# A change to a kernel

A Trainium2 kernel in raw Bass. Each change is traced through the code before it is run; then its result is given, and at the end why.

## The inputs

From the reference program:

~~~python
D_MODEL = 1024
BATCH = 1
SEQ = 256
DEPTH = 1
N_ATTN_HEADS = 8
SUB_HEAD_DIM = 64
V_HEAD_DIM = 2 * SUB_HEAD_DIM
ATTN_WIDTH = N_ATTN_HEADS * V_HEAD_DIM
ROPE_THETA = 10000.0
Q_BLOCK = 128
LAMBDA_BASE = 0.8
LAMBDA_AMP = 0.6
LAMBDA_RATE = 0.3
LRU_WIDTH = 1024
LRU_BLOCKS = 8
LRU_BLOCK_DIM = LRU_WIDTH // LRU_BLOCKS
CONV_WIDTH = 4
CONV_PAD_LEFT = (CONV_WIDTH - 1) // 2
CONV_PAD_RIGHT = CONV_WIDTH - 1 - CONV_PAD_LEFT
LRU_C = 8.0
N_DIRECTIONS = 2
N_GATED_BRANCHES = 2
PROJ_WIDTH = 3 * ATTN_WIDTH + 2 * LRU_WIDTH + N_GATED_BRANCHES * D_MODEL
SPLIT_POINTS = (ATTN_WIDTH, 2 * ATTN_WIDTH, 3 * ATTN_WIDTH,
                3 * ATTN_WIDTH + LRU_WIDTH, 3 * ATTN_WIDTH + 2 * LRU_WIDTH)
N_GROUPS = 4
EXPERTS_PER_GROUP = 4
N_EXPERTS = N_GROUPS * EXPERTS_PER_GROUP
TOP_K_IN_GROUP = 2
EXPERT_HIDDEN = 512
TOKEN_BLOCK = 128
RMS_EPS = 1e-6
DEPTH_2 = 2
HEAD_DIM = 64
N_HEADS = 4
BRANCH_WIDTH = N_HEADS * HEAD_DIM
N_BRANCHES = 4
MLA_Q_RANK = 192
MLA_V_DIM = 64
def setup_inputs(seed=0):
    out = dict(first_inputs(seed))
    for name, value in second_inputs(seed + 1).items():
        if name != "x":
            out[name + "_2"] = value
    return out
def setup_inputs(seed=0):
    import zlib
    import numpy as np
    out = dict(_drawn_inputs(seed))
    spreads = {}
    factors = {'q_norm_gain': 4.316,
     'k_norm_gain': 2.798,
     'lambda_k2': 5.161,
     'lru_ba': 8.0,
     'lru_bi': 5.261,
     'b_group_router': 4.428,
     'b_expert_router': 3.267,
     'mla_q_norm_2': 8.0,
     'mla_kv_norm_2': 8.0,
     'nsa_pos_2': 4.771,
     'nsa_b1_2': 8.0,
     'nsa_b2_2': 8.0,
     'b_merge_2': 8.0}
    for name, (base, spread) in spreads.items():
        noise = np.random.default_rng([zlib.crc32(name.encode()), seed]).standard_normal(out[name].shape)
        drawn = base * np.exp(spread * noise) if base else spread * noise
        out[name] = __import__('jax').numpy.asarray(drawn.astype(out[name].dtype))
    for name, factor in factors.items():
        out[name] = (out[name] * factor).astype(out[name].dtype)
    return out
~~~

## The kernel

This version passes the check below. Parts that the changes do not touch are left out, as marked.

~~~python
import math
from contextlib import ExitStack
import numpy as np
import concourse.bass as bass
from concourse import mybir
P = 128
SEQ = 256
NT = SEQ // P
D = 1024
NC = D // P
PROJ = 7168
HEADS = 8
SUB = 64
VD = 2 * SUB
# ... lines 15 to 19 left out
LAYERS = 2
PROJ2 = 3564
H2 = 4
HD = 64
BW = H2 * HD
MQ, MKV, MN, MR = 192, 128, 64, 32
# ... lines 26 to 34 left out
AQ, AK, AV, AG = 0, 256, 512, 768
BCQ, BCKV, BKPE, BG = 1024, 1216, 1344, 1376
CQ, CKC, CKS, CVS, CKW, CVW, CGT, CG = 1632, 1888, 2016, 2080, 2144, 2208, 2272, 2284
DQ, DK, DV, DG = 2540, 2796, 3052, 3308
# ... lines 39 to 48 left out
    at, table = 0, {}
# ... lines 50 to 61 left out
    def __init__(self, eng, sem, base=0):
        self.eng, self.sem, self.base, self.n = eng, sem, base, 0
# ... lines 64 to 70 left out
def two_blocks(nc, w, out, dbg=None):
# ... lines 72 to 74 left out
    with ctx:
        def sb(name, shape, dt=f32):
            return ctx.enter_context(nc.sbuf_tensor(name, shape, dt))
        def sem(name):
            return ctx.enter_context(nc.semaphore(name))
# ... lines 80 to 83 left out
        act_hi = sb("act_high", [P, NC, SEQ], f32r)
        act_lo = sb("act_low", [P, NC, SEQ], f32r)
        with nc.sbuf_tensor("mid_scratch", [P, 2 * SLOT], f32) as mid_scratch:
            pass
        mid_hi = sb("mid_high", [P, NC, SEQ], f32r)
        mid_lo = sb("mid_low", [P, NC, SEQ], f32r)
        x_tm = sb("x_tokens", [P, NT, D])
        par = sb("params", [P, N_PARAMS])
        tiny = sb("tiny", [P, 264])
# ... lines 93 to 98 stand in the diff
        fetch_i = sb("fetched_pairs", [P, 4], mybir.dt.int32)
        with nc.sbuf_tensor("arena", [P, 12 * SLOT], f32) as arena:
            pass
        with ExitStack() as overlay:
# ... lines 103 to 107 left out
            picked = [[over(f"picked_{half}{b}", SLOT)[:, :].rearrange("p (c t) -> p c t", c=NC)
                       for half in ("high", "low")] for b in range(2)]
        with ExitStack() as overlay:
# ... lines 111 to 116 stand in the diff
            return arena[:, n * SLOT:(n + k) * SLOT]
        def fm(n):
            return slot(n).rearrange("p (c t) -> p c t", c=NC)
# ... lines 120 to 124 left out
        def lpar(name, a=0, b=None):
            at, n = LAYER_PARAMS[name]
            return layer_par[:, at + a:at + (n if b is None else b)]
        def bank(b, n=1):
            return psum[:, b * 512:(b + n) * 512]
        ident = prm("ident")
# ... lines 131 to 139 left out
        tile_used = sem("tile_used")
        block_free = [sem(f"block_free{p}") for p in range(2)]
# ... lines 142 to 166 left out
        mid_hi_ready = sem("mid_high_ready")
# ... lines 168 to 185 left out
        merged_ready = sem("merged_ready")
# ... lines 187 to 189 left out
        layer_par_in = sem("layer_vectors_in")
        mask_in, layer_in, gain_in = sem("masks_in"), sem("layer_params_in"), sem("gain_in")
        l_act_own, l_dve_own = sem("layer_act_own"), sem("layer_dve_own")
        prep_pe = sem("prepared_pe")
        keys_doubled = sem("keys_doubled")
# ... lines 195 to 201 stand in the diff
        l_exp = sem("l_exp")
        l_turned = sem("l_turned")
# ... lines 204 to 216 left out
        ordered = sem("experts_ordered")
# ... lines 218 to 237 left out
        def k_major(m, k0, c0, n=512):
# ... lines 239 to 244 left out
        L_TILES, RING_FROM, RING_TO = 40, 32, 16
# ... lines 246 to 248 left out
        T_LRUO = len(tiles)
# ... lines 250 to 255 left out
        T_MOE = len(tiles)
        tiles += [(None, 512)] * (6 * EXPERTS)
        T_LAYERS = len(tiles)
# ... lines 259 to 280 left out
        SMALL_AT, at = [], T_MOE + 32
# ... lines 282 to 313 left out
        def chunk_at(k, n):
            at = 1024 * (k // 2) + k % 2 * n
            return slice(at, at + n)
        def pair(g):
            return bank(2 * (g % 2), 2)
        block = ctx.enter_context(nc.Block())
        def halves_of(n, r=0):
            return 2 * n + r * 2
        def split_halves(n, r=0):
            return halves_of(n - sum(unsplit(i) for i in range(n)), r - 2 * (r // L_TILES))
        def load_tile(sp, i, r=0, source=None):
            before = i - RAW_SLOTS if r else max(earlier_in_slot(i), default=None)
            if before is not None and unsplit(before):
                sp.wait_ge(tile_used, halves_of(before + 1, r))
# ... lines 328 to 357 left out
        xn = tm(11)
# ... lines 359 to 376 left out
        def turn_rows_pe(pe, k, src, t):
            pe.wait_ge(src_ready, 2 * k + t + 1)
            if t == 0:
                pe.wait_ge(turned_lo, 4 * k)
            for c in range(NC):
                last = pe.transpose(rows_bank(c, t), src[:, t, c * P:(c + 1) * P], ident)
                if c % 4 == 3:
                    last.then_inc(turned, 1)
# ... lines 385 to 433 left out
        def half_used(last, k):
            if k % 2:
                last.then_inc(tile_used, 1)
        def block_start(pe, g, rb=0):
            if g >= 2:
                pe.wait_ge(block_free[g % 2], g // 2 + rb)
        def token_tile(pe, i, g, h, a_hi, a_lo, r=0, rb=0, halves=2, k0=0, k1=4):
            n = tiles[i][1]
            if h == 0 and k0 == 0:
                block_start(pe, g, rb)
            for k in range(k0, k1):
                half_ready(pe, i, k, r)
                for t in range(NT):
                    for q, (a, b) in enumerate(passes(a_hi, a_lo, i)):
                        last = pe.matmul(pair(g)[:, t * 512:t * 512 + n], a[:, 4 * h + k, t * P:(t + 1) * P],
                                         b[:, chunk_at(k, n)], start=(h == 0 and k == 0 and q == 0),
                                         stop=(h == halves - 1 and k == 3 and q == 2))
                half_used(last, k)
        def token_rows(pe, i, g, h, t, a_hi, a_lo, r=0, rb=0, halves=2, c0=0, turn=None, rows=None, between=None):
            n = tiles[i][1]
            if h == 0 and rows is not None:
                pe.wait_ge(x_rows, rows + t)
# ... lines 456 to 487 left out
        def first_feature_tile(pe, i, g, a_hi, a_lo, turn):
            block_start(pe, g)
            def some(k, qs):
                for s in range(4):
                    for q in qs:
                        a, b = passes(a_hi, a_lo, i)[q]
                        last = pe.matmul(pair(g)[:, s * SEQ:(s + 1) * SEQ], b[:, k * 512 + s * P:k * 512 + (s + 1) * P],
                                         a[:, k, :], start=(k == 0 and q == 0 and s % 2 == 0), stop=False,
                                         skip_group_check=True)
# ... lines 497 to 508 left out
        def feature_tile(pe, i, g, h, a_hi, a_lo, r=0, rb=0, k0=0, k1=4):
            if h == 0 and k0 == 0:
                block_start(pe, g, rb)
            for k in range(k0, k1):
                half_ready(pe, i, k, r)
                for s in range(4):
                    for q, (a, b) in enumerate(passes(a_hi, a_lo, i)):
                        last = pe.matmul(pair(g)[:, s * SEQ:(s + 1) * SEQ], b[:, k * 512 + s * P:k * 512 + (s + 1) * P],
                                         a[:, 4 * h + k, :], start=(h == 0 and k == 0 and q == 0 and s % 2 == 0),
                                         stop=(h == 1 and k == 3 and q == 2), skip_group_check=True)
                half_used(last, k)
# ... lines 520 to 541 left out
        h_fm = [fm(5), squared.rearrange("p (c t) -> p c t", c=NC)]
        def a_probs(g):
# ... lines 544 to 553 stand in the diff
                    last = token_rows(pe, i0 + 2 + j, g0 + j, 1, t, a_hi, a_lo, r, rb,
                                      between=turn_next if (t, j) == (1, 1) else None)
                if t == 0:
                    last.then_inc(out_rows, 1)
# ... lines 558 to 562 left out
        def free_both(dve, count):
            dve.wait_ge(x_rows, count)
            for p in range(2):
                dve.nop().then_inc(block_free[p], 1)
# ... lines 567 to 569 left out
        def first_pe(pe):
# ... lines 571 to 600 left out
            def fill(n):
                for _ in range(n):
# ... lines 603 to 605 left out
                    a_hi, a_lo = (act_hi, act_lo) if i < T_LRUO else (mid_hi, mid_lo)
# ... lines 607 to 620 left out
            def scores(g):
# ... lines 622 to 626 left out
                for hh in range(2):
                    for c in range(2):
                        rows = slice(c * SUB, (c + 1) * SUB)
# ... lines 630 to 670 left out
            out_tiles(pe, T_OUT, T_OUT // 2, mid_hi, mid_lo, lambda h: pe.wait_ge(mid_lo_ready, 2 + h))
        def first_act(act):
# ... lines 673 to 715 left out
            def sigmoids(d):
                if d:
                    act.wait_ge(lru_scan, 1)
                for c in range(NC):
                    act.wait_ge(lru_mm, d * NC + c + 1)
                    for m, (dst, b) in enumerate(((r_fm, "ba"), (i_fm, "bi"))):
                        nc.scalar.activation(dst[:, c, :], bank(4 + c % 4)[:, m * SEQ:(m + 1) * SEQ], ACT.Sigmoid,
                                             bias=prm(b, d * NC + c, d * NC + c + 1)).then_inc(lru_sig, 1)
# ... lines 724 to 764 left out
            for n in range(8):
# ... lines 766 to 771 left out
                nc.scalar.activation(dst, bank(4 + n % 4).rearrange("p (h t) -> p h t", h=2), ACT.Copy,
                                     scale=(SUB ** -0.5 if n < 4 else 1.0)).then_inc(qk_copied, 1)
# ... lines 774 to 792 left out
            for g in range(GA):
# ... lines 794 to 797 left out
                for s in range(4):
                    nc.scalar.activation(p[:, s, :], bank(4, 2)[:, s * SEQ:(s + 1) * SEQ], ACT.Exp,
                                         bias=a_nb[:, s:s + 1], accum_out=a_sum[:, 4 * (g % 2) + s:4 * (g % 2) + s + 1])\
# ... lines 801 to 821 left out
            for part in range(2):
                act.wait_ge(merged_ready, part + 1)
                cs4 = slice(4 * part, 4 * part + 4)
# ... lines 825 to 828 left out
        def first_dve(dve):
# ... lines 830 to 886 left out
            for m in range(2):
                a, b = prm("lam", 2 * m * SUB, (2 * m + 1) * SUB), prm("lam", (2 * m + 1) * SUB, (2 * m + 2) * SUB)
                own.done(dve.tensor_tensor_reduce(out=slot(0)[:, 512 + m * SUB:512 + (m + 1) * SUB], in0=a, in1=b,
                                                  scale=1.0, scalar=0.0, op0=ALU.mult, op1=ALU.add,
# ... lines 891 to 997 left out
            def head_scale(t):
# ... lines 999 to 1002 left out
                rows = o_tm[:, t, :].rearrange("p (m n) -> p m n", n=VD)
# ... lines 1004 to 1045 left out
            def merged_low(part):
                dve.wait_ge(mid_hi_ready, 2 + part)
                cs4 = slice(4 * part, 4 * part + 4)
# ... lines 1049 to 1548 left out
        def first_hidden_low(dve, half):
            dve.wait_ge(hid_hi, half + 1)
            rows = slice(2 * half, 2 * half + 2)
# ... lines 1552 to 1691 left out
        def pair_places(dve, own, q):
# ... lines 1693 to 1701 left out
            to = place_i[:, these[0]:these[0] + k]
# ... lines 1703 to 1731 left out
        def moe_dve(dve, own):
# ... lines 1733 to 1813 left out
            dve.wait_ge(block_free[(DB_DOWN[DENSE - 1] + 1) % 2], (DB_DOWN[DENSE - 1] + 1) // 2 + 1)
# ... lines 1815 to 1826 left out
            dve.wait_ge(tile_used, halves_of(D_DOWN[DENSE][1] + 1))
# ... lines 1828 to 1880 left out
        def moe_pool(pool):
            pool.wait_ge(merged_ready, 2)
# ... lines 1883 to 1895 left out
            for i in range(SPARSE):
# ... lines 1897 to 1906 left out
                if i < MEDIUM:
                    to, rows, n = pairs[:, :], y_stage[i % 2], 2 * SEQ
                else:
                    to, rows, n = pairs[:, :].rearrange("r (h n) -> (r h) n", h=2), y_stage[i % 2][:, 0:512], 4 * SEQ
# ... lines 1911 to 1917 left out
        L_BLOCKS = 28
        W_GATE, W_CMP, W_OUT = 14, 23, 36
# ... lines 1920 to 1923 left out
        TB, BB = T_LAYERS, T_MOE // 2 + 16
        def gate_tile(n):
            return n + (W_GATE if n < GATES_FIRST else W_CMP + 2 - GATES_FIRST if n < GATES_LAST else
                        W_CMP + 4 - GATES_FIRST)
        def gate_block(b):
            return b + (8 if b < 5 else 9 if b < 6 else 14)
        def branch_block(half, br):
            return 16 + 2 * half + br if br < 2 else 20 + 2 * half + br
        def ahead(n):
            return 3 if n + 3 < RING_TO or n >= RING_FROM - 2 else 4 if n in (W_CMP - 2, W_CMP - 1) else 2
# ... lines 1934 to 1939 stand in the diff
            at = (2 * br + cc if br < 2 else cc) * SEQ
            return pair(BB + B_TURN[br // 3 * 3])[:, at:at + SEQ]
        KINDS = ["A", "D", "B", "cmp", "slc", "win"]
# ... lines 1943 to 1945 left out
        ROUNDS = [t + 1 if kind != "cmp" else 1 for kind, t in GROUPS_L]
        FIRST_ROUND = [sum(ROUNDS[:g]) for g in range(NG + 1)]
        NR = FIRST_ROUND[NG]
        G = [gate_tile(n) for n in range(16)]
        AHEAD = [[(5, 0, 4)], [(6, 2, 4)], [(13, 0, 4)], [(G[0], 2, 4)], [(G[5], 0, 4)], [(G[6], 2, 4)],
                 [("turn", 0, 1), (G[10], 0, 3)], [(G[11], 0, 2)], [("turn", 3), ("branch", 0, 0)], [("branch", 1, 0)],
# ... lines 1952 to 1958 stand in the diff
        kTs = arena[:, 7168:8192].rearrange("p (h t) -> p h t", h=4)
        gates = slot(4, 4)
# ... lines 1961 to 1988 left out
        def keys_of(kind, t, h, half=0):
# ... lines 1990 to 2006 left out
        def layer_pe(pe, l):
            r, rb = l * L_TILES, l * (L_BLOCKS // 2)
# ... lines 2009 to 2011 left out
            for t in range(NT):
                for i in range(2):
                    token_rows(pe, TB + i, BB, i, t, act_hi, act_lo, r, rb, turn=k, rows=3 + 2 * l,
                               between=(lambda: turn_rows_pe(pe, k, xn, 1)) if (t, i) == (0, 1) else None)
            for i in range(2, EARLY_A):
                token_tile(pe, TB + i, BB + i // 2, i % 2, act_hi, act_lo, r, rb)
            def evicted(g):
                pe.wait_ge(block_free[(BB + g) % 2], (BB + g) // 2 + 1 + rb)
            def filler(i, k0=0, k1=4):
                if i < W_GATE:
# ... lines 2022 to 2028 stand in the diff
                elif what == "branch":
                    branch_product(*parts)
# ... lines 2031 to 2039 left out
            def prepare(kind):
                if kind in ("A", "D"):
# ... lines 2042 to 2052 left out
                    turn_heads(6, heads(kk, P, 2), P).then_inc(prep_pe, 1)
# ... lines 2054 to 2061 left out
                elif kind == "B":
# ... lines 2063 to 2070 left out
                    last.then_inc(prep_pe, 1)
# ... lines 2072 to 2082 left out
                    last.then_inc(prep_pe, 1)
# ... lines 2084 to 2089 left out
                    last.then_inc(prep_pe, 1)
# ... lines 2091 to 2093 left out
                elif kind == "cmp":
# ... lines 2095 to 2102 left out
                    last.then_inc(prep_pe, 1)
                    filler(G[8])
                    pe.wait_ge(prep_dve, 7 + l * 8)
                    for pos in range(CMP_BLOCK):
# ... lines 2107 to 2112 left out
                        if n == 15:
                            last.then_inc(tile_used, 2)
# ... lines 2115 to 2117 left out
                    pe.matmul(bank(5)[:, 0:2 * NCP], hid_tm, fold, start=True, stop=True).then_inc(prep_pe, 1)
# ... lines 2119 to 2123 left out
                    pe.matmul(bank(7)[0:NCP, 0:HD], hidT[:, 1, :], lpar("w2", HD, 2 * HD), start=True, stop=True)\
                        .then_inc(prep_pe, 1)
# ... lines 2126 to 2128 left out
            def scores(g):
# ... lines 2130 to 2132 left out
                if kind in STACKED:
                    for p in range(2):
                        for z in range(2):
                            rows, h = slice(z * HD, (z + 1) * HD), 2 * z + p
# ... lines 2137 to 2145 left out
            def turn_branches(*brs):
                if brs[0] == 2:
                    pe.wait_ge(l_out, NG + l * NG)
                else:
                    pe.wait_ge(l_out, 6 + l * NG)
                    block_start(pe, BB + B_TURN[brs[0]], rb)
                for b in brs:
                    for cc in range(2):
                        for t in range(NT):
# ... lines 2155 to 2176 stand in the diff
                    if kind != "A":
                        prepare(kind)
# ... lines 2179 to 2212 left out
                                             values_of(kind, kt, h), start=(kt == 0), stop=(kt == kts - 1))
                    last.then_inc(l_pv, 1)
# ... lines 2215 to 2225 stand in the diff
            k = l * 2 + 3
            def feed(n, parts=(0, 1)):
                high(act, TB + n + ahead(n), r, parts)
            def evict(g):
                n = tiles[TB + 2 * g][1]
                j = COLUMN_BLOCKS[g]
                act.wait_ge(tile_used, halves_of(TB + 2 * g + 2, r))
                src = pair(BB + g).rearrange("p (t n) -> p t n", t=NT)[:, :, 0:n]
                nc.scalar.activation(proj[:, :, 512 * j:512 * j + n], src, ACT.Copy)\
                    .then_inc(block_free[(BB + g) % 2], 1)
            def evicted(g):
                act.wait_ge(block_free[(BB + g) % 2], (BB + g) // 2 + 1 + rb)
# ... lines 2238 to 2255 stand in the diff
            norm_act(act, l + 2, 0)
            high(act, TB + min(l, 1), r)
            act.wait_ge(layer_par_in, 16 + l * 16)
            turn_rows_act(act, k, act_hi, NGAIN, 0)
            if l == 0:
                high(act, TB + 1, r)
# ... lines 2262 to 2265 left out
            def take_queries(kind, n, b=4):
                act.wait_ge(prep_pe, n + l * 8)
                w_ = rows_of(kind)
                if kind in STACKED:
                    return nc.scalar.activation(qTs[:, 0:2, :], bank(b).rearrange("p (h t) -> p h t", h=2), ACT.Copy,
                                                scale=float(HD) ** -0.5)
# ... lines 2272 to 2283 left out
            feed(1)
            evict(0)
# ... lines 2286 to 2291 stand in the diff
            feed(4)
            def prepare(kind):
# ... lines 2294 to 2304 left out
                elif kind == "B":
                    high(act, TB + gate_tile(2) + 2, r, (0,))
                    act.wait_ge(prep_pe, 3 + l * 8)
                    cT = slot(6)[:, 0:768].rearrange("p (k t) -> p k t", k=3)
                    nc.scalar.activation(cT[:, 0, :], bank(4)[:, 0:SEQ], ACT.Copy, scale=lpar("mqg", 0, 1))
                    nc.scalar.activation(cT[0:MQ - P, 1, :], bank(4)[0:MQ - P, SEQ:2 * SEQ], ACT.Copy,
                                         scale=lpar("mqg", 1, 2)[0:MQ - P])
# ... lines 2312 to 2314 left out
                    act.wait_ge(prep_pe, 4 + l * 8)
                    nc.scalar.activation(proj[:, :, 0:384], bank(6, 2).rearrange("p (t n) -> p t n", t=NT)[:, :, 0:384],
                                         ACT.Copy).then_inc(prep_act, 1)
# ... lines 2318 to 2320 left out
                    nc.scalar.activation(y_tm[:, :, 512:768].rearrange("p t (h n) -> p t h n", h=4),
                                         kv[:, :, :, MN:MN + HD], ACT.Copy).then_inc(prep_act, 1)
# ... lines 2323 to 2325 left out
                elif kind == "cmp":
                    take_queries(kind, 6, 5)
                    nc.scalar.activation(kTs[:, 0:2, :], bank(7).rearrange("p (h t) -> p h t", h=2),
                                         ACT.Copy).then_inc(prep_act, 1)
                    feed_gate(8)
                    act.wait_ge(tile_used, halves_of(TB + W_CMP + 2, r))
                    nc.scalar.activation(hid_tm, bank(4)[:, 0:CMP_HID], ACT.Copy).then_inc(prep_act, 1)
                    act.wait_ge(prep_pe, 7 + l * 8)
# ... lines 2334 to 2337 left out
                    act.wait_ge(prep_pe, 8 + l * 8)
# ... lines 2339 to 2342 left out
            def logs(g):
# ... lines 2344 to 2352 left out
                nc.scalar.activation(p, p, ACT.Ln, bias=1.0).then_inc(l_logs, 1)
# ... lines 2354 to 2365 left out
            def copies(g, rd):
# ... lines 2367 to 2371 left out
                nc.scalar.activation(pTs[0:keys, :], bank(6)[0:keys, :], ACT.Copy).then_inc(l_copied, 1)
# ... lines 2373 to 2400 left out
            half_tanh(1, BG).then_inc(gates_ready, 1)
            squares()
# ... lines 2403 to 2409 stand in the diff
            feed_gate(1)
            for g, (kind, t) in enumerate(GROUPS_L):
# ... lines 2412 to 2433 left out
                if kind == "win":
                    if t == 0:
                        g = BB + branch_block(1, 1)
                        act.wait_ge(block_free[g % 2], g // 2 + 1 + rb)
                        high(act, TB + RING_FROM, r)
                    feed_gate(12 + t)
            feed_gate(14)
# ... lines 2441 to 2449 stand in the diff
            merged_high(1)
            feed(W_OUT)
            if l + 1 < LAYERS:
                high(act, TB, r + L_TILES)
            return own
        def layer_dve(dve, l):
            own = Own(dve, l_dve_own, l * OWN_DVE)
            r, rb = l * L_TILES, l * (L_BLOCKS // 2)
            k = l * 2 + 3
            def feed(n, parts=(0, 1)):
                low(dve, TB + n + ahead(n), r, parts)
# ... lines 2461 to 2468 left out
            def take_keys(kind, n):
                dve.wait_ge(prep_pe, n + l * 8)
# ... lines 2471 to 2506 left out
            def prepare(kind):
# ... lines 2508 to 2518 left out
                elif kind == "B":
# ... lines 2520 to 2529 left out
                    for t in range(NT):
                        own.done(dve.tensor_copy(kk[:, t, :, MN:MQK], kr[:, t, :, :].broadcast_to([P, 4, MR])))
                    own.wait()
                    dve.nop().then_inc(prep_dve, 1)
# ... lines 2534 to 2539 stand in the diff
                    own.done(dve.tensor_copy(kv, bank(4)[:, 0:SEQ]))
                    blocks_f = slot(11)[:, 1024:2048].rearrange("p (s n) -> p s n", s=CMP_BLOCK)
# ... lines 2542 to 2544 left out
                    for v in range(2):
                        rows_v = slice(HD * v, HD * v + HD)
                        for a in range(2):
                            m = NCP - a
                            own.done(dve.tensor_tensor(blocks_f[rows_v, 16 * a:16 * a + 16, NCP * v:NCP * v + m],
                                                       kv[rows_v, :, a:a + m],
                                                       bc(lpar("pos", 16 * a, 16 * a + 16)[rows_v], [HD, 16, m]),
# ... lines 2552 to 2562 stand in the diff
                s = score_bank(kind, t).rearrange("p (h k) -> p h k", h=4)[:, :, 0:n]
                def rows_mask(m):
                    return mask[m][:, t, 0:n].unsqueeze(1).broadcast_to([P, 4, n])
                dve.wait_ge(l_scores, g + 1 + l * NG)
                if kind == "D":
# ... lines 2568 to 2581 left out
                    if t:
                        dve.nop().then_inc(block_free[(BB + D_SCORES) % 2], 1)
# ... lines 2584 to 2623 left out
            def output(g, kind, t, factor):
                br = {"A": 0, "B": 1, "cmp": 2, "slc": 2, "win": 2, "D": 3}[kind]
                y = y_tm[:, t, BW * br:BW * br + BW]
                y4 = y.rearrange("p (h n) -> p h n", h=4)
                gate = proj[:, t, (AG, BG, CG, DG)[br]:(AG, BG, CG, DG)[br] + BW]
# ... lines 2629 to 2631 left out
                if kind == "D":
                    dve.tensor_tensor(y, o, gate, ALU.mult).then_inc(l_out, 1)
                elif kind in ("A", "B"):
                    own.done(dve.tensor_tensor(y4, o4, bc(factor, [P, 4, HD]), ALU.mult))
                    own.wait()
                    dve.tensor_tensor(y, y, gate, ALU.mult).then_inc(l_out, 1)
                elif kind == "cmp":
                    dve.tensor_tensor(y4, o4, bc(factor, [P, 4, HD]), ALU.mult).then_inc(l_out, 1)
                else:
# ... lines 2641 to 2646 left out
                    else:
                        own.done(dve.tensor_tensor(y, y, part, ALU.add))
                        own.wait()
                        dve.tensor_tensor(y, y, gate, ALU.mult).then_inc(l_out, 1)
            def begin(g, steps=(0, 1)):
                if g >= 2:
# ... lines 2653 to 2658 stand in the diff
                    for cc in range(2):
                        last = dve.scalar_tensor_tensor(mid_lo[:, 2 * b + cc, :], turned_at(b, cc), 0.5,
                                                        mid_hi[:, 2 * b + cc, :].bitcast(f32), ALU.mult, ALU.subtract)
                    last.then_inc(turned_lo, 1)
                if brs[0] != 2:
                    dve.wait_ge(turned_lo, 4 * k + 4 + TURN_ORDER[brs[-1]] + 1)
                    dve.nop().then_inc(block_free[(BB + B_TURN[brs[0]]) % 2], 1)
            def free(block):
                g = BB + block
# ... lines 2668 to 2675 stand in the diff
            def add_part(half, br):
                m = merged_part(half, 0)
                free(branch_block(half, br))
                own.wait()
                added = dve.tensor_tensor(m, m, merged_part(half, br), ALU.add)
                if br == 3:
                    added.then_inc(merged_ready, 1)
# ... lines 2683 to 2690 stand in the diff
            feed(3)
            if l == 0:
# ... lines 2693 to 2716 left out
            dve.wait_ge(gates_ready, 3 + 3 * l)
            silu(1, BG)
# ... lines 2719 to 2725 stand in the diff
                if PREPARED[g]:
# ... lines 2727 to 2733 stand in the diff
                if (kind, t) == ("cmp", 0):
                    turned_low(0, 1)
# ... lines 2736 to 2738 left out
                    begin(g + 1)
                if kind == "slc":
# ... lines 2741 to 2747 stand in the diff
                if kind == "cmp":
                    feed(G[10 + t], (0, 1) if t == 0 else (0,))
                if (kind, t) == ("slc", 0):
                    feed(G[11], (1,))
# ... lines 2752 to 2754 left out
                if kind == "win":
                    if t == 0:
# ... lines 2757 to 2771 stand in the diff
            gated(0, 3)
            add_part(0, 3)
            gated(1, 2)
# ... lines 2775 to 2782 stand in the diff
            if l + 1 < LAYERS:
                low(dve, TB, r + L_TILES)
# ... lines 2785 to 2787 left out
            if l + 1 < LAYERS:
# ... lines 2789 to 2793 left out
            dve.wait_ge(tile_used, halves_of(TB + W_OUT + 4, r))
# ... lines 2795 to 2797 left out
        def merged_part(half, br):
            at = ((0, 2560, 4608, 5632), (1024, 3584, 6656, 2560))[half][br]
            return arena[:, at:at + 1024]
        def layer_params(pool, l):
            pool.dma_start(layer_par[:, :], w["layer_params"][bass.ds(l, 1)].rearrange("o k n -> (o k) n"))\
                .then_inc(layer_par_in, 16)
# ... lines 2804 to 2808 left out
        def double_keys(pool, l):
            pool.wait_ge(prep_pe, 2 + l * 8)
            for g in (4, 6):
                pool.wait_ge(block_free[(BB + g) % 2], (BB + g) // 2 + 1 + l * (L_BLOCKS // 2))
            for n, at in enumerate((CKS, CKW)):
                pool.tensor_copy(two_keys(n).rearrange("p t (z n) -> p t z n", z=2),
                                 proj[:, :, at:at + HD].unsqueeze(2).broadcast_to([P, NT, 2, HD])).then_inc(keys_doubled, 1)
        def layer_sp(sp, l):
# ... lines 2817 to 2835 left out
            def branches(br):
                for half in range(2):
                    rows = one("w_branch_2")[:, br:br + 2, :, 512 * half:512 * half + 512]
# ... lines 2839 to 2849 left out
        def last_act(act):
            roots_ready(act)
            for t in range(NT):
                act.wait_ge(x_rows, 3 + 2 * LAYERS + t)
# ... lines 2854 to 2859 left out
        def last_sp(sp):
            for t in range(NT):
                sp.wait_ge(out_ready, t + 1)
                sp.dma_start(out[0][t * P:(t + 1) * P, :], xn[:, t, :]).then_inc(stored, 16)
# ... lines 2864 to 2881 left out
        def _(pool):
            pool.memset(slot(6)[:, 0:1024], 0.0).then_inc(pairs_clear, 1)
            pool.wait_ge(lo_ready, halves_of(2))
# ... lines 2885 to 2890 left out
            for l in range(LAYERS):
                for g in (BB - 2, BB - 1):
                    pool.wait_ge(block_free[g % 2], g // 2 + 1 + l * (L_BLOCKS // 2))
                flat = "o k n -> (o k) n"
                up = w["mla_w_uq_2"][bass.ds(l, 1)]
# ... lines 2896 to 2902 stand in the diff
                    layer_params(pool, l + 1)
            pool.wait_ge(mid_lo_ready, 2 * LAYERS + 3)
# ... lines 2905 to 2954 left out
def pack(inputs):
    cols = lambda a: np.ascontiguousarray(np.asarray(a).reshape(-1, P).T)
    rows = lambda a: np.tile(np.asarray(a).reshape(1, -1), (P, 1))
# ... lines 2958 to 2978 left out
def pack_layer(i, l):
    cols = lambda a: np.ascontiguousarray(np.asarray(a).reshape(-1, P).T)
    rows = lambda a: np.tile(np.asarray(a).reshape(1, -1), (P, 1))
# ... lines 2982 to 3002 left out
    arrays.update(params=pack(inputs), masks=masks(), cmp_masks=cmp_masks(),
                  final_gain=np.tile(np.asarray(inputs["final_norm_g_2"]).reshape(1, -1), (P, 1)))
# ... lines 3005 to 3010 left out
~~~

## The check

Each version is built for the chip and then run in the instruction-level simulator with its race detector on. The run must end, and the outputs must be finite and agree with the reference within bounds. A version can fail by a data race, a semaphore race, a deadlock, NaN or inf, wrong values, a read of memory that it has not written, or a refusal by the build. The simulator fills memory that was never written with NaN and refuses most reads of bytes that still belong to an earlier tile.

## Change 1, to the kernel above

~~~diff
--- before.py
+++ after.py
@@ -93,6 +93,7 @@
         layer_par = sb("layer_params", [P, N_LAYER_PARAMS])
         extra = sb("extra", [P, 272])
         key_bias = sb("key_bias", [P, 2])
+        bias_rows = sb("gate_bias_rows", [4 * NC, P])
         key_bias_in = sem("key_bias_in")
         order_i = sb("expert_order", [P, EXPERTS], mybir.dt.int32)
         place_i = sb("pair_places", [P, SPARSE], mybir.dt.int32)
@@ -111,6 +112,7 @@
             over("moe_scratch_again", 7 * SLOT, f32)
             pair_rows = over("pair_rows", 2 * SLOT, f32)[:, :].rearrange("p (t z n) -> p t z n", t=NT, z=2)
         pairs = nc.dram_tensor("pairs", (2 * SEQ, D), f32, kind="Internal").ap()
+        bias_flat = nc.dram_tensor("gate_bias_flat", (LAYERS * 4 * NC, P), f32, kind="Internal").ap()
         pair_inputs = nc.dram_tensor("pair_inputs", (2 * SEQ, D), f32, kind="Internal").ap()
         psum = ctx.enter_context(nc.psum_tensor("psum", [P, 8 * 512], f32))
         def slot(n, k=1):
@@ -195,7 +197,9 @@
         prep_act = sem("prepared_act")
         prep_dve = sem("prepared_dve")
         gates_ready = sem("branch_gates")
-        bias_halved = sem("merge_bias_halved")
+        bias_turned, bias_copied, bias_stored = sem("gate_bias_turned"), sem("gate_bias_copied"), sem("gate_bias_stored")
+        bias_in = [sem(f"gate_bias_in{z}") for z in range(2)]
+        gates_done, merged_turned = sem("gates_done"), sem("merged_turned")
         l_scores = sem("l_scores")
         l_logs = sem("l_logs")
         l_shift = sem("l_shift")
@@ -544,10 +548,12 @@
             return slot(11)[:, (g % 2) * 1024:(g % 2 + 1) * 1024].rearrange("p (s k) -> p s k", s=4)
         def a_probs_turned(g):
             return slot(7)[:, (g % 2) * 512:(g % 2 + 1) * 512]
-        def out_tiles(pe, i0, g0, a_hi, a_lo, merged_split, r=0, rb=0, turn_next=None):
+        def out_tiles(pe, i0, g0, a_hi, a_lo, merged_split, r=0, rb=0, turn_next=None, turn_half=None):
             merged_split(0)
             for j in range(2):
                 token_tile(pe, i0 + j, g0 + j, 0, a_hi, a_lo, r, rb)
+                if j == 0 and turn_half is not None:
+                    turn_half()
             merged_split(1)
             for t in range(NT):
                 for j in range(2):
@@ -1934,6 +1940,10 @@
         def branch_tile(half, br):
             return (W_EARLY if br < 2 else W_LATE) + half
         TURN_ORDER = {0: 0, 1: 1, 3: 2, 2: 3}
+        def gates_of(b, n=1):
+            return gates[:, 1024 * b:1024 * (b + n)]
+        def merged_bank(half):
+            return bank(4 + 2 * half, 2).rearrange("p (c t) -> p c t", c=4)
         def turned_at(br, cc):
             if br == 2:
                 return bank(6)[:, cc * SEQ:(cc + 1) * SEQ]
@@ -1952,7 +1962,7 @@
                  [(G[12], 0, 2)], [(G[13], 0, 2)]]
         BETWEEN = [[(6, 0, 2)], [(7, 0, 2), (7, 2, 4)], [(G[0], 0, 2)], [(G[1], 0, 2), (G[1], 2, 4)],
                    [(G[6], 0, 2)], [(G[7], 0, 2), (G[7], 2, 4)], [(G[10], 3, 4)], [(G[11], 2, 4)],
-                   [("branch", 0, 1)], [("branch", 1, 1, 0, 2), ("branch", 1, 1, 2, 4)],
+                   [("branch", 0, 1)], [("branch", 1, 1, 0, 1), ("branch", 1, 1, 1, 2)],
                    [(G[12], 2, 4)], [(G[13], 2, 3), (G[13], 3, 4)]]
         D_SCORES = 7
         proj = arena[:, 0:NT * PROJ2].rearrange("p (t n) -> p t n", t=NT)
@@ -2022,7 +2032,7 @@
                     token_tile(pe, TB + i, BB + i // 2, i % 2, act_hi, act_lo, r, rb, k0=k0, k1=k1)
                 else:
                     n = G.index(i)
-                    feature_tile(pe, TB + i, BB + gate_block(n // 2), n % 2, act_hi, act_lo, r, rb, k0, k1)
+                    token_tile(pe, TB + i, BB + gate_block(n // 2), n % 2, act_hi, act_lo, r, rb, k0=k0, k1=k1)
             def step(what, *parts):
                 if what == "turn":
                     turn_branches(*parts)
@@ -2155,22 +2165,31 @@
                             last = pe.transpose(turned_at(b, cc)[:, t * P:(t + 1) * P],
                                                 y_tm[:, t, (2 * b + cc) * P:(2 * b + cc + 1) * P], ident)
                     last.then_inc(turned, 1)
-            def branch_product(half, br, s0=0, s1=4):
+            def branch_product(half, br, t0=0, t1=NT):
                 i, g = TB + branch_tile(half, br), BB + branch_block(half, br)
-                if s0 == 0:
+                if t0 == 0:
                     if half == 0:
                         pe.wait_ge(turned_lo, 4 * k + 4 + TURN_ORDER[br] + 1)
                     block_start(pe, g, rb)
                     half_ready(pe, i, 2 * (br % 2), r)
-                for s in range(s0, s1):
+                for t in range(t0, t1):
                     for kc in range(2):
-                        at = chunk_at(2 * (br % 2) + kc, 512).start + s * P
                         for q, (a, b) in enumerate(passes(mid_hi, mid_lo, i)):
-                            last = pe.matmul(pair(g)[:, s * SEQ:(s + 1) * SEQ], b[:, at:at + P],
-                                             a[:, 2 * br + kc, :], start=(kc == 0 and q == 0 and s % 2 == 0),
-                                             stop=(kc == 1 and q == 2), skip_group_check=True)
-                if s1 == 4:
+                            last = pe.matmul(pair(g)[:, t * 512:(t + 1) * 512], a[:, 2 * br + kc, t * P:(t + 1) * P],
+                                             b[:, chunk_at(2 * (br % 2) + kc, 512)], start=(kc == 0 and q == 0),
+                                             stop=(kc == 1 and q == 2))
+                if t1 == NT:
                     last.then_inc(tile_used, 1)
+            def turn_merged(half):
+                pe.wait_ge(merged_ready, 2 * l + 3 + half)
+                m = merged_part(half, 0)
+                for c in range(4):
+                    for t in range(NT):
+                        last = pe.transpose(merged_bank(half)[:, c, t * P:(t + 1) * P],
+                                            m[:, t * 512 + c * P:t * 512 + (c + 1) * P], ident)
+                last.then_inc(merged_turned, 1)
+            pe.wait_ge(layer_par_in, 16 + l * 16)
+            pe.transpose(bank(7)[0:4 * NC, SEQ:SEQ + P], lpar("bm"), ident).then_inc(bias_turned, 1)
             prepare("A")
             for g, (kind, t) in enumerate(GROUPS_L):
                 if PREPARED[g]:
@@ -2215,11 +2234,13 @@
             filler(G[14])
             turn_branches(2)
             filler(G[15])
-            for half in range(2):
-                for br in (2, 3):
-                    branch_product(half, br)
+            branch_product(0, 2)
+            branch_product(0, 3)
+            branch_product(1, 2)
+            turn_merged(0)
+            branch_product(1, 3)
             out_tiles(pe, TB + W_OUT, BB + B_LOUT, act_hi, act_lo, lambda h: pe.wait_ge(mid_lo_ready, 2 * l + 4 + h), r, rb,
-                      (lambda: turn_rows_pe(pe, k + 2, xn, 0)) if l + 1 < LAYERS else None)
+                      (lambda: turn_rows_pe(pe, k + 2, xn, 0)) if l + 1 < LAYERS else None, lambda: turn_merged(1))
         def layer_act(act, l):
             own = Own(act, l_act_own, l * OWN_ACT)
             r, rb = l * L_TILES, l * (L_BLOCKS // 2)
@@ -2238,18 +2259,15 @@
             def half_tanh(br, at):
                 return nc.scalar.activation(y_tm[:, :, BW * br:BW * br + BW], proj[:, :, at:at + BW], ACT.Tanh,
                                             scale=0.5)
+            def gate_tanh(b):
+                g = BB + gate_block(b)
+                act.wait_ge(block_free[g % 2], g // 2 + 1 + rb)
+                nc.scalar.activation(gates_of(b), gates_of(b), ACT.Tanh, scale=0.5).then_inc(gates_done, 1)
             def feed_gate(n, last_half=True):
-                early = n in (9, 11)
-                feed(gate_tile(n), (0,) if early else (0, 1))
-                if n % 2:
-                    g = BB + gate_block(n // 2)
-                    act.wait_ge(tile_used, halves_of(TB + gate_tile(n) + 1, r))
-                    for s in range(4):
-                        c = 4 * (n // 2) + s
-                        last = nc.scalar.activation(gates[:, c * SEQ:(c + 1) * SEQ], pair(g)[:, s * SEQ:(s + 1) * SEQ],
-                                                    ACT.Tanh, bias=lpar("bm", c, c + 1), scale=0.5)
-                    last.then_inc(block_free[g % 2], 1)
-                if early and last_half:
+                feed(gate_tile(n), (0,) if n == 11 else (0, 1))
+                if n % 2 and n > 1:
+                    gate_tanh(n // 2 - 1)
+                if n == 11 and last_half:
                     feed(gate_tile(n), (1,))
             roots_ready(act)
             act.wait_ge(x_rows, 3 + 2 * l)
@@ -2286,6 +2304,10 @@
             feed(2)
             feed(3)
             take_queries("A", 1).then_inc(prep_act, 1)
+            act.wait_ge(bias_turned, l + 1)
+            if l:
+                act.wait_ge(bias_stored, 16 * l)
+            nc.scalar.activation(bias_rows[:, :], bank(7)[0:4 * NC, SEQ:SEQ + P], ACT.Copy).then_inc(bias_copied, 1)
             evict(1)
             evicted(1)
             half_tanh(0, AG).then_inc(gates_ready, 1)
@@ -2403,7 +2425,6 @@
             exps(3)
             act.wait_ge(prep_dve, 3 + l * 8)
             nc.scalar.activation(m_rt, m_ms, ACT.Sqrt).then_inc(prep_act, 1)
-            act.wait_ge(bias_halved, l + 1)
             feed_gate(0)
             copies(3, 0)
             copies(3, 1)
@@ -2441,9 +2462,10 @@
             turned_high(2)
             feed_gate(15)
             def merged_high(half):
-                act.wait_ge(merged_ready, 2 * l + 3 + half)
+                act.wait_ge(merged_turned, 2 * l + 1 + half)
                 cs4 = slice(4 * half, 4 * half + 4)
-                nc.scalar.activation(act_hi[:, cs4, :], fm(0)[:, cs4, :], ACT.Copy, scale=0.5).then_inc(mid_hi_ready, 1)
+                nc.scalar.activation(act_hi[:, cs4, :], merged_bank(half), ACT.Copy, scale=0.5).then_inc(mid_hi_ready, 1)
+            gate_tanh(7)
             feed(W_LATE)
             merged_high(0)
             feed(W_LATE + 1)
@@ -2534,6 +2556,7 @@
                     feed(G[3])
                     take_keys(kind, 5)
                     feed(G[4])
+                    gate_sum(1)
                 elif kind == "cmp":
                     dve.wait_ge(prep_pe, 6 + l * 8)
                     kv = slot(11)[:, 0:SEQ]
@@ -2552,11 +2575,12 @@
                                                        ALU.add))
                     own.wait()
                     dve.nop().then_inc(prep_dve, 1)
+                    gate_sum(3)
                     feed(gate_tile(8))
                     dve.wait_ge(prep_pe, 8 + l * 8)
                     dve.tensor_tensor(vcmp, bank(7)[0:NCP, 0:HD], lpar("b2v", 0, HD)[0:NCP], ALU.add)\
                         .then_inc(prep_dve, 1)
-                    feed(G[9], (0,))
+                    gate_sum(4)
             def arguments(g, kind, t, steps=(0, 1)):
                 n = NCP if kind == "cmp" else (t + 1) * P
                 p = probs[g % 2][:, :, 0:n]
@@ -2653,6 +2677,11 @@
                     dve.wait_ge(l_turned, FIRST_ROUND[g - 1] + l * NR)
                     dve.wait_ge(l_out, g - 1 + l * NG)
                 arguments(g, *GROUPS_L[g], steps)
+            def gate_sum(b):
+                g = BB + gate_block(b)
+                dve.wait_ge(bias_in[b // 4], 32 * (l + 1))
+                dve.wait_ge(tile_used, halves_of(TB + gate_tile(2 * b + 1) + 1, r))
+                dve.tensor_tensor(gates_of(b), pair(g), gates_of(b), ALU.add).then_inc(block_free[g % 2], 1)
             def turned_low(*brs):
                 for b in brs:
                     dve.wait_ge(turned_hi, 4 * k + 4 + TURN_ORDER[b] + 1)
@@ -2668,8 +2697,8 @@
                 dve.wait_ge(block_free[g % 2], g // 2 + 1 + rb)
             def gated(half, br):
                 g = BB + branch_block(half, br)
-                gate = gates[:, 2048 * br + 1024 * half:2048 * br + 1024 * half + 1024]
-                free(gate_block(2 * br + half))
+                gate = gates_of(2 * br + half)
+                dve.wait_ge(gates_done, 8 * l + 2 * br + half + 1)
                 dve.wait_ge(tile_used, halves_of(TB + branch_tile(half, br), r) + br % 2 + 1)
                 dve.scalar_tensor_tensor(merged_part(half, br), gate, 1.0, pair(g), ALU.add, ALU.mult)\
                     .then_inc(block_free[g % 2], 1)
@@ -2683,8 +2712,6 @@
                 else:
                     own.done(added)
             feed(0)
-            dve.wait_ge(layer_par_in, 16 + l * 16)
-            dve.tensor_scalar(lpar("bm"), lpar("bm"), 0.5, None, ALU.mult).then_inc(bias_halved, 1)
             feed(1)
             feed(2)
             take_keys("A", 1)
@@ -2719,7 +2746,9 @@
             feed(G[0])
             scaled()
             output(3, "D", 1, None)
-            feed(G[1])
+            feed(G[1], (0,))
+            gate_sum(0)
+            feed(G[1], (1,))
             for g, (kind, t) in enumerate(GROUPS_L):
                 if g < 4:
                     continue
@@ -2727,7 +2756,7 @@
                     prepare(kind)
                     begin(g)
                 if (kind, t) == ("cmp", 0):
-                    feed(G[9], (1,))
+                    feed(G[9])
                 if (kind, t) == ("B", 0):
                     feed(G[5])
                 factor = factors(g, kind, t)
@@ -2741,7 +2770,10 @@
                     gated(t, 0)
                 dve.wait_ge(l_out, g - 1 + l * NG)
                 if (kind, t) == ("B", 1):
+                    gate_sum(2)
                     feed(G[6])
+                if (kind, t) == ("cmp", 1):
+                    gate_sum(5)
                 output(g, kind, t, factor)
                 if (kind, t) == ("B", 1):
                     feed(G[7])
@@ -2757,15 +2789,17 @@
                         low(dve, TB + RING_FROM, r)
                     feed(G[12 + t])
                     add_part(t, 1)
+            gate_sum(6)
             feed(G[14])
             dve.wait_ge(l_out, NG + l * NG)
             dve.nop().then_inc(src_ready, 2)
             turned_low(2)
             feed(G[15])
+            gate_sum(7)
             def merged_low(half):
                 dve.wait_ge(mid_hi_ready, 2 * l + 4 + half)
                 cs4 = slice(4 * half, 4 * half + 4)
-                dve.scalar_tensor_tensor(act_lo[:, cs4, :], fm(0)[:, cs4, :], 0.5, act_hi[:, cs4, :].bitcast(f32), ALU.mult,
+                dve.scalar_tensor_tensor(act_lo[:, cs4, :], merged_bank(half), 0.5, act_hi[:, cs4, :].bitcast(f32), ALU.mult,
                                          ALU.subtract).then_inc(mid_lo_ready, 1)
             gated(0, 2)
             add_part(0, 2)
@@ -2775,8 +2809,8 @@
             merged_low(0)
             add_part(1, 2)
             gated(1, 3)
+            add_part(1, 3)
             feed(W_LATE)
-            add_part(1, 3)
             feed(W_LATE + 1)
             merged_low(1)
             feed(W_OUT)
@@ -2896,7 +2930,20 @@
                 pool.dma_start(uq[:, 0, :], up[:, 0:P].rearrange(flat)).then_inc(layer_in, 16)
                 pool.dma_start(uq[0:MQ - P, 1, :], up[:, P:MQ].rearrange(flat)).then_inc(layer_in, 16)
                 pool.dma_start(ukv, w["mla_w_ukv_2"][bass.ds(l, 1)].rearrange(flat)).then_inc(layer_in, 16)
+                pool.wait_ge(bias_copied, l + 1)
+                pool.dma_start(bias_flat[4 * NC * l:4 * NC * (l + 1), :], bias_rows[:, :]).then_inc(bias_stored, 16)
                 double_keys(pool, l)
+                pool.wait_ge(bias_stored, 16 * (l + 1))
+                for z in range(2):
+                    if z == 0:
+                        pool.wait_ge(tile_used, halves_of(TB + W_GATE, l * L_TILES))
+                    else:
+                        pool.wait_ge(prep_pe, 4 + l * 8)
+                    at = 4 * NC * l + 2 * NC * z
+                    rows = bias_flat[at:at + 2 * NC, :].rearrange("(o b c) n -> o b (c n)", o=1, b=4)
+                    to = gates_of(4 * z, 4).rearrange("p (b t n) -> p b t n", b=4, t=NT)
+                    for t in range(NT):
+                        pool.dma_start(to[:, :, t, :], rows.broadcast_to([P, 4, 512])).then_inc(bias_in[z], 16)
                 if l + 1 < LAYERS:
                     for g in (BB + gate_block(6), BB + gate_block(7)):
                         pool.wait_ge(block_free[g % 2], g // 2 + 1 + l * (L_BLOCKS // 2))
~~~

### Trace

1. The hunks in order.
 - `bias_rows` [32,128] fp32 in SBUF, and DRAM `bias_flat` (64,128).
 - Semaphores: `bias_halved` goes; `bias_turned`, `bias_copied`, `bias_stored`, `bias_in[2]`, `gates_done`, `merged_turned` come.
 - `out_tiles` gains `turn_half`.
 - Helpers `gates_of` and `merged_bank` (banks 4-5, 6-7).
 - `BETWEEN` splits the branch by t; the gate filler becomes `token_tile`.
 - PE: `branch_product` is token-major, `turn_merged` is added, and a bias transpose goes into bank 7.
 - ACT: `gate_tanh`, the bias copy, `merged_high` from PSUM.
 - DVE: `gate_sum` calls, `gated` waits on `gates_done`, `merged_low` reads PSUM, feeds move.
 - Pool: store bias, broadcast it into `gates`.

2. Bias transpose. `lpar("bm")` must be [128,32], since the old code used columns c up to 4*(15//2)+3 = 31. Its transpose is [32,128], into `bank(7)[0:32, 256:384]`. PE waits `layer_par_in` >= 16+16l. ACT waits `bias_turned` >= l+1, copies to `bias_rows`, increments `bias_copied`. Is bank 7 in use by `prepare("A")`? That is emitted just afterwards on PE, and `turn_heads(6, heads(kk, P, 2), P)` names bank 6 in a visible branch for A/D. The same queue writes bank 7 only in order, but a later PE write at columns 256:384 before ACT's read would race. `take_queries("A", 1)` reads bank 4 before the ACT copy. The body for A is partly left out, so whether columns 256:512 of bank 7 are written there is unseen. With kk 2 chunks of 256 columns each at bank 6, a two-head turn fills only 512 columns, bank 6. Column offset SEQ suggests that bank 7's first 256 columns may be in use by A and the rest free. Start flags on transposes clear bits over the bank, but transposes do not accumulate.

3. Could DVE `take_keys("A", 1)` read bank 7 while PE transposes or ACT copies? It waits `prep_pe` >= 1, after the bias transpose on PE. DVE and ACT reads of different columns in the same bank could be a bank conflict; the kernel already has ACT and DVE reading pieces of banks in stages. ACT's copy follows `take_queries("A",1)`, which also waits `prep_pe` 1, so DVE `take_keys("A",1)` and the ACT bias copy run near each other. Which bank does A's `take_keys` read? Lines 2471 onward are left out. For "cmp", queries are bank 5 and keys bank 7; for A/D, queries are bank 4 and the visible `turn_heads(6, ...)` places keys at 6. Bank 7 for A keys is not shown.

4. `bias_rows` reuse. Layer 1's copy waits `bias_stored` >= 16; Pool's store of layer 0 increments 16. Closed. Pool waits `bias_copied` l+1, then stores, then waits `bias_stored` 16(l+1) before reading `bias_flat`, the completion wait the Trainium skill's DMA page asks for.

5. Broadcast shapes. `bias_flat[at:at+16]`, viewed "(o b c) n -> o b (c n)" with b=4, c=4, gives [1,4,512], broadcast to [128,4,512]. `to` is [128,4,2,512]; `to[:, :, t, :]` is [128,4,512]. Block b covers features 512b..512b+511; z=0 gives blocks 0-3 and z=1 blocks 4-7, which matches old chunk c = 4*(n//2)+s. Two DMAs of 16 give 32 per layer, and `bias_in[z]` >= 32(l+1) covers both. The two DMAs share the semaphore, but the wait is for the full total, and layer 1's follow layer 0's wait. Closed.

6. What else lives in `gates` = `slot(4, 4)`, floats 8192..12287 if a slot is 2048 (proj spans 7128, `kTs` 7168:8192)? Slots 4-7 = 8192:16384. The B branch uses `cT = slot(6)[:, 0:768]`, inside blocks 4-7 (12288..). z=1 waits `prep_pe` >= 4, after PE finished reading `cT` for the product whose completion is `prep_pe` 4. Is anything else there read later? `uq`/`ukv` sit in unprinted places and are read by the same matmuls. Previously gate block 4 was written by `feed_gate(9)` in cmp, and blocks 2-3 (12288?) need rechecking.

7. Step 6's block address: `gates_of(4)` = 8192+4096 = 12288 = slot 6. So `cT` lies in block 4, after `prep_pe` 4. z=0 covers slots 4 and 5, awaited through `tile_used` at `halves_of(TB+W_GATE)`, 14 tiles, so projections are done. Old first write of block 0 was after `feed_gate(1)`, following `copies(3,1)`; the new one is much earlier. Does something before that live in slots 4-5: `xn = tm(11)` is elsewhere; A and D work such as `kk`, `qTs`, `probs` are partly unprinted. Layer 0's `gates` are read last by `gated(1,3)`, before layer 0's `merged_ready`, hence before layer 1's projections. `merged_part(1,0)` etc. lie at 1024..7679, inside proj. For layer 0, MoE slots are last used before `x_rows`, an ordering the passing kernel relies on through projection.

8. Removed waits. `bias_halved` went with the halving; tanh now uses scale 0.5 of (z+b), equal to 0.5z+0.5b. `bm` is no longer altered; PE reads it after `layer_par_in`. `layer_params(pool, l+1)` overwrites after Pool's waits on gate blocks 6 and 7, long after the transpose. DVE's dropped `layer_par_in` wait is implied by `bias_in`, by ACT's `act.wait_ge(layer_par_in...)` chain, and by `prep_pe` through PE's new wait.

9. `gate_sum(b)`: DVE waits `tile_used` for tile 2b+1, reads `pair(g)` [128,1024] with `gates_of(b)`: one PSUM input, legal. It increments `block_free`, and `gate_tanh(b)` waits g//2+1+rb. Order of `block_free` increments per parity: same engine DVE now performs the gates; evictions come from ACT. A block start waits g//2, hence both prior. Blocks 0-4 are groups 8..12, then 14 (b=5), then 20,21 (b=6,7). `D_SCORES` = 7 and `B_TURN` fill in. A tanh wait of g//2+1+rb remains valid since later blocks exceed it.

10. Deadlock test. `feed_gate(3)` on ACT runs `gate_tanh(0)`; `feed_gate(15)` runs `gate_tanh(6)`, then `gate_tanh(7)`. Eight increments in order, so `gated` index 2br+half: (half 0, br 0) needs 1, (half 1, br 0) 2, (half 0, br 1) 3, (half 1, br 1) 4, (half 0, br 2) 5. DVE `gated(t,0)` occurs at "slc" and needs tanh 1 and 2; ACT has run tanh up to block 4 by `feed_gate(11)`. Does `gate_tanh(4)` at `feed_gate(11)` follow `gate_sum(4)` in cmp prepare: yes. `gate_sum(5)` sits at cmp 1 and needs tile G[11]; G[11]'s second half feed for DVE occurs at ("slc",0): `feed(G[11], (1,))`. That feed is of the tile `ahead` of G[11], 2 to 3 tiles further, so it does not gate G[11] itself. PE consumes `(G[11],0,2)` at AHEAD index 7 and `(G[11],2,4)` at BETWEEN index 7, cmp t=1's own slot, after its turning and before l_pv; `gate_sum(5)` comes after `factors(g)` and before `output`, which waits PV, and PE's G[11] does not wait for that `output`.

11. `gate_sum(1)` at the end of B's prepare needs G[3]; BETWEEN index 3 runs (G[1],2,4), and G[2], G[3] are in the B prepare fillers, like the prior `feed(G[3])` wait. `gate_sum(2)` at ("B",1) needs G[5], run at AHEAD 4. `gate_sum(3)` needs G[7], BETWEEN 5, before cmp. `gate_sum(4)` after `prep_pe` 8 needs G[9]; its filler lies in cmp's preparation, where `feed(G[9], (0,))` formerly waited for half of it. Now the whole G[9] is needed before `feed(G[9])`, and ACT's `feed_gate(9)` feeds both halves. PE `block_start` of G[10] needs block 12 freed, by `gate_sum(4)`; `("turn",0,1)` precedes it and waits `l_out` 6. No visible cycle.

12. Merged turning. `turn_merged(0)` writes banks 4-5 after `branch_product(1,2)`; last score users there precede `l_out`. `turn_merged(1)` writes banks 6-7, where `turned_at(2, cc)` = bank 6 was read by `turned_low(2)` ahead of `gated(0,2)`; the `merged_ready` wait covers it. Half 0 reads `m[:, t*512+c*128 ...]`, [128,128], matching pair(g)'s (t,n) layout. `merged_ready` counts 2l+3+half, produced by `add_part(half,3)`, in both halves on DVE; `gated(1,3)` needs `branch_product(1,3)`, after `turn_merged(0)`, fine. `add_part(1,3)` moved ahead of `feed(W_LATE)`, so `turn_merged(1)` finds it without needing out tile 1's DVE feeds; out tile 0 is fed at W_LATE or earlier.

13. `merged_high(1)` follows `feed(W_LATE+1)` on ACT, needs `merged_turned` 2l+2, after out tile 0 on PE; `ahead` at 33 and up is 3, so W_LATE feeds tile 37, while out tile 36 was fed earlier. `out_tiles` order: `merged_split(0)` waits `mid_lo_ready` 2l+4, given by `merged_low(0)`, before `add_part(1,2)` on DVE. No cycle. `moe_pool` waits on `merged_ready` >= 2 are unaffected.

14. Forecast: the arithmetic, the counts and the semaphore chains close. The riskiest access is the bias broadcast into slots 4-7 early, closed for slot 6 by `pool.wait_ge(prep_pe, 4 + l * 8)` and by the `tile_used` wait for slots 4-5; tenants in unprinted lines and bank 7's columns 256:384 remain the residual doubt. A pass is the likelier outcome, with a data race next.

Verdict before the run: it passes the check (chance of passing: 66 in 100).

### Result

The version passed the check. It also gave the right result on a Trainium2 chip.

## Why change 1 passed

A near version failed with a semaphore race:

~~~text
SemaphoreRace: Pool (I-960) increments semaphore 179:gate_bias_in from 32 to 48 and is not ordered after DVE (I-9106)'s wait for it >= 32, which can be met by Pool (I-957) (incremented it to 16), Pool (I-958) (incremented it to 32) and also by Pool (I-958) (incremented it to 32) and this update: on hardware the wait may pass after either.
~~~

From that version to this one:

~~~diff
--- before.py
+++ after.py
@@ -199,5 +199,6 @@
         gates_ready = sem("branch_gates")
         bias_turned, bias_copied, bias_stored = sem("gate_bias_turned"), sem("gate_bias_copied"), sem("gate_bias_stored")
-        bias_in, gates_done, merged_turned = sem("gate_bias_in"), sem("gates_done"), sem("merged_turned")
+        bias_in = [sem(f"gate_bias_in{z}") for z in range(2)]
+        gates_done, merged_turned = sem("gates_done"), sem("merged_turned")
         l_scores = sem("l_scores")
         l_logs = sem("l_logs")
@@ -2679,5 +2680,5 @@
             def gate_sum(b):
                 g = BB + gate_block(b)
-                dve.wait_ge(bias_in, 64 * l + 32 * (b // 4 + 1))
+                dve.wait_ge(bias_in[b // 4], 32 * (l + 1))
                 dve.wait_ge(tile_used, halves_of(TB + gate_tile(2 * b + 1) + 1, r))
                 dve.tensor_tensor(gates_of(b), pair(g), gates_of(b), ALU.add).then_inc(block_free[g % 2], 1)
@@ -2943,5 +2944,5 @@
                     to = gates_of(4 * z, 4).rearrange("p (b t n) -> p b t n", b=4, t=NT)
                     for t in range(NT):
-                        pool.dma_start(to[:, :, t, :], rows.broadcast_to([P, 4, 512])).then_inc(bias_in, 16)
+                        pool.dma_start(to[:, :, t, :], rows.broadcast_to([P, 4, 512])).then_inc(bias_in[z], 16)
                 if l + 1 < LAYERS:
                     for g in (BB + gate_block(6), BB + gate_block(7)):
~~~

The near version broke at the bias broadcast: four Pool DMAs per layer, with DVE starting to consume after the first two. `bias_in = [sem(f"gate_bias_in{z}") for z in range(2)]` gives each half its own count. `dve.wait_ge(bias_in[b // 4], 32 * (l + 1))` is then met within a layer only by that half's two DMAs, 16 each.

The near version put all four on one semaphore. Its wait in layer 0 for 32 could be met by I-957 and I-958, or by I-958 together with I-960, a z=1 DMA that Pool issues after `pool.wait_ge(prep_pe, 4 + l * 8)`, which nothing orders after DVE's wait or after the increments that the wait counted. The rule behind the message: an increment that a wait did not count, and that could stand in for one that it counted, races with it when it is ordered neither after the wait nor after the increments that the wait counted. The Trainium skill's DMA page gives the mechanism: two DMAs in flight on one semaphore can fill each other's count before the earlier one has landed.

Across layers the same semaphore is reused. Pool's waits on `block_free` for `gate_block(6)` and `gate_block(7)`, which `gate_sum(6)` and `gate_sum(7)` increment, put layer 1's DMAs after every layer 0 wait. The passing version also gave the right result on the chip.

The trace in hindsight. The forecast was right. Step 5 decided it: "the wait is for the full total". It did not name the `block_free` waits that order layer 1's DMAs after layer 0's waits, nor ask about the two halves sharing a count.

Step 6, "blocks 2-3 (12288?)": block 2 starts at 8192 + 2048 = 10240. The same step's "floats 8192..12287" for `slot(4, 4)` is also wrong: four slots of 2048 run to 16383, as its own "8192:16384" says. Step 7, "inside proj": `merged_part(1, 2)` spans 6656 to 7679, past `proj`, which ends at 2 * 3564 = 7128.

Steps 2 and 3 (A's use of bank 7), 7 (earlier tenants of slots 4 and 5), 10 and 11 (filler order), 12 (score users) and 13 (the value of `W_LATE`) rest partly on left-out lines. The pass shows no failure from them under the check.

To carry over. When DMAs for separately consumed parts are added, check that every later DMA on the same semaphore is ordered after the consumer's wait for the earlier part or after the increments which that wait counts, and find the wait that orders reuse in the next layer.
